# A change to a kernel

A Trainium2 kernel in raw Bass. Each change is traced through the code before it is run; then its result is given, and at the end why.

## The inputs

From the reference program:

~~~python
D_MODEL = 1024
BATCH = 1
SEQ = 256
DEPTH = 2
FOX_HEADS = 4
FOX_HEAD_DIM = 64
MOBA_HEADS = 4
MOBA_HEAD_DIM = 64
MOBA_BLOCK = 256
MOBA_TOPK = 3
MOBA_Q_CHUNK = 32
MLA_HEADS = 8
MLA_NOPE_DIM = 64
MLA_ROPE_DIM = 32
MLA_V_DIM = 64
MLA_Q_RANK = 256
MLA_KV_RANK = 128
ROPE_THETA = 10000.0
T5_BUCKETS = 32
T5_MAX_DISTANCE = 128
Q_BLOCK = 128
D_FF = -(-8 * D_MODEL // (3 * 256)) * 256
RMS_EPS = 1e-6
FOX_W = FOX_HEADS * FOX_HEAD_DIM
MOBA_W = MOBA_HEADS * MOBA_HEAD_DIM
MLA_W = MLA_HEADS * MLA_V_DIM
MIX_WIDTH = FOX_W + MOBA_W + MLA_W
IN_SIZES = (FOX_W, FOX_W, FOX_W, FOX_HEADS, MOBA_W, MOBA_W, MOBA_W, MLA_Q_RANK, MLA_KV_RANK, MLA_ROPE_DIM)
IN_WIDTH = 3 * FOX_W + FOX_HEADS + 3 * MOBA_W + MLA_Q_RANK + MLA_KV_RANK + MLA_ROPE_DIM
DEPTH_2 = 4
CHUNK = 64
N_MIXERS = 3
NORM_EPS = 1e-6
N_SUBLAYER_NORMS = 6
HG_EXPAND = 128
HG_HEADS = D_MODEL // HG_EXPAND
HG_F_DIM = HG_HEADS * HG_EXPAND
HG_V_DIM = D_MODEL // HG_HEADS
HG_BLOCK = 16
HG_MID = HG_BLOCK // 2
def setup_inputs(seed=0):
    out = dict(first_inputs(seed))
    for name, value in second_inputs(seed + 1).items():
        if name != "x":
            out[name + "_2"] = value
    return out
def setup_inputs(seed=0):
    import zlib
    import numpy as np
    out = dict(_drawn_inputs(seed))
    spreads = {}
    factors = {}
    for name, (base, spread) in spreads.items():
        noise = np.random.default_rng([zlib.crc32(name.encode()), seed]).standard_normal(out[name].shape)
        drawn = base * np.exp(spread * noise) if base else spread * noise
        out[name] = __import__('jax').numpy.asarray(drawn.astype(out[name].dtype))
    for name, factor in factors.items():
        out[name] = (out[name] * factor).astype(out[name].dtype)
    return out
~~~

## The kernel

This version passes the check below. Parts that the changes do not touch are left out, as marked.

~~~python
from contextlib import ExitStack, contextmanager
import numpy as np
import concourse.bass as bass
from concourse import mybir
F32 = mybir.dt.float32
F32R = mybir.dt.float32r
U32 = mybir.dt.uint32
ALU = mybir.AluOpType
ACT = mybir.ActivationFunctionType
AXX = mybir.AxisListType.X
P = 128
S = 256
NT = S // P
D = 1024
KD = D // P
# ... lines 16 to 19 left out
UNIT = 2080
RING = 3
EPS = 1e-6
NEG = -1e30
BIG = 3e38
HD = 64
IN_W = 1956
FOX_Q, FOX_K, FOX_V, MOBA_Q, MOBA_K, MOBA_V, C_Q, C_KV = 0, 256, 512, 772, 1028, 1284, 1540, 1796
ROPE = 32
# ... lines 29 to 32 left out
ADA_W = 2 * D
T5_W = 384
# ... lines 35 to 55 left out
def constants():
# ... lines 57 to 65 left out
    half = ROPE // 2
# ... lines 67 to 73 left out
    bucket = np.where(n < 16, n, np.minimum(large, 31))
# ... lines 75 to 88 left out
class Steps:
# ... lines 90 to 94 left out
    def step(self, name, sem=None, by=1):
        sem = sem or self.own
        key = sem.name
        self.count[key] = self.count.get(key, 0) + by
        if name:
            self.table[name] = (sem, self.count[key], tuple(i for i, _, _ in self.loops))
        return by
    def alias(self, other, name):
        self.table[other] = self.table[name]
    def sem_of(self, name):
        return self.table[name][0] if name in self.table else self.own
    def at(self, name, back=0):
        if name not in self.table:
            return 1
        sem, value, where = self.table[name]
        mine = {i: reg for i, reg, _ in self.loops}
        for i in where:
            if i not in mine:
                value += (self.trips[i] - 1) * self.per.get((i, sem.name), 0)
        if back:
            value -= back * self.per.get((self.loops[-1][0], sem.name), 0)
        for i in where:
            if i in mine:
                value = mine[i] * self.per.get((i, sem.name), 0) + value
        return value
    def units(self, value, which, ring=None):
        for i, reg, units in self.loops:
            value = reg * (16 * units[which] // ring if ring else units[which]) + value
        return value
# ... lines 124 to 129 left out
        before, r, n = dict(self.count), self.r, self.n
# ... lines 131 to 140 left out
def program(nc, A, out, table, per, trips):
    ctx = ExitStack()
    with ctx:
        def sb(name, shape, dt=F32):
            return ctx.enter_context(nc.sbuf_tensor(name, shape, dt))
        x = sb("x", [P, NT, D])
        xn = sb("xn", [P, NT, D])
        tmp = sb("tmp", [P, D])
        junk = sb("junk", [P, D], mybir.dt.bfloat16)
        raw = [sb(f"raw{i}", [P, UNIT]) for i in range(RING)]
# ... lines 151 to 154 left out
        a_hi = sb("a_hi", [P, 3, S], F32R)
        a_lo = sb("a_lo", [P, 3, S], F32R)
        ident = sb("ident", [P, P])
        ones = sb("ones", [P, P])
        stat = sb("stat", [P, 4, 8])
# ... lines 160 to 166 stand in the diff
            n = int(np.prod(shape))
            v = M[:, at[0]:at[0] + n]
            at[0] += n
            assert at[0] <= M.shape[1], at[0]
            names = "abcd"[:len(shape)]
            if len(shape) == 1:
                return v
            return v.rearrange(f"p ({' '.join(names)}) -> p {' '.join(names)}", **dict(zip(names[1:], shape[1:])))
# ... lines 175 to 181 stand in the diff
        B = [b[:, :] for b in B]
        def sem(name):
            return ctx.enter_context(nc.semaphore(name))
        tensor_step, scalar_step = sem("tensor_step"), sem("scalar_step")
        vector_step, gpsimd_step = sem("vector_step"), sem("gpsimd_step")
        unit_loaded = [sem(f"unit_loaded{i}") for i in range(RING)]
        job_loaded = [sem(f"job_loaded{i}") for i in range(RING)]
        job_summed = sem("job_summed")
# ... lines 190 to 196 stand in the diff
        nobody_waits = sem("nobody_waits")
        def steps(eng, own, start=()):
            return Steps(eng, own, nobody_waits, table, per, trips, start)
        skew = nc.dram_tensor("skew", (4, P * (T5_W + 1)), F32, kind="Internal").ap()
# ... lines 201 to 203 left out
        acc = m([ADA_W])
        tri = m([NT, S])
        causal = m([S])
        cs = m([2, NT, ROPE // 2])
        bforget = m([4])
        t5_bias = m([4, S])
        qf, kf, qm, km = m([4, S]), m([4, S]), m([2, S]), m([4, S])
        vfm = m([NT, 512])
        lat = m([NT, 420])
# ... lines 213 to 226 stand in the diff
        osb = xn
        at[0] = 0
# ... lines 229 to 245 left out
        at[0] = 0
# ... lines 247 to 256 left out
        lamrow = m([4, HD])
        lam2 = m([16])
        diff_row = m([S])
        do = xn
        at[0] = 0
        counts = m([4, S])
# ... lines 263 to 269 stand in the diff
            return w[r0:r0 + k * P, :].rearrange("(k p) n -> p k n", p=P)
        hgrn_units = [(g * D + c * CH) for c in range(4) for g in ((1, 0, 2, 3) if c else (2, 3, 1, 0))]
        def gains(p):
            if p[0] in "MF":
                a, b = {"M": (C_MIXA, C_MIXB), "F": (C_FFNA, C_FFNB)}[p[0]]
# ... lines 275 to 308 left out
        def _(sp):
# ... lines 310 to 319 left out
            def ada_unit(l, third, k):
                load(A["w_ada"][l][k * P:k * P + P, third * ADA_W:third * ADA_W + ADA_W], 1)
                st.n -= 1
# ... lines 323 to 326 left out
            def ffn(p, wgu, wdn):
                def jobs(place):
                    for n, (what, i) in enumerate(jobs_of(p).get(place, ()), job_number(p, place, 0) or 0):
# ... lines 330 to 334 left out
                        if what == "gate":
                            c = 2 * ADA_W + D
                            src = A["w_ada"][int(p[1])][2 * i * P:2 * i * P + 2 * P, c:c + D].rearrange("(k p) n -> p k n", p=P)
                            sp.dma_start(shape3(job_raw[slot], 2), src).then_inc(job_loaded[slot], 16)
                        else:
                            src = A["w_ada"][1][i * P:i * P + P, what * ADA_W:what * ADA_W + ADA_W]
# ... lines 341 to 367 left out
                    down(NCH - 2)
                down(NCH - 1)
# ... lines 370 to 377 stand in the diff
                           "q_f": cols(w_in, FOX_Q, CH), "k_f": cols(w_in, FOX_K, CH), "q_m": cols(w_in, MOBA_Q, CH),
                           "k_m": cols(w_in, MOBA_K, CH), "v_m": cols(w_in, MOBA_V, CH), "uq": wrows(A["w_uq"][l], 0, 2)}
                for e in MIX_LOADS[l]:
                    if e[0] == "m":
                        ada_unit(l, 1, int(e[1:]))
# ... lines 383 to 386 left out
                        load(w_ukv[:, c * 512:c * 512 + 512], 1)
                    elif e[:3] == "out":
# ... lines 389 to 394 stand in the diff
                if i % 3 == 0:
                    for c in hgrn_units:
                        load(cols(A["hgrn_w_in_2"][i // 3], c, CH))
                    out_rows(A["hgrn_w_out_2"][i // 3])
# ... lines 399 to 413 left out
        def _(pe):
# ... lines 415 to 518 left out
            def whole_input(p):
                for t in range(NT):
                    transposes(p, xn, t)
# ... lines 522 to 616 left out
            def mixer1(l):
# ... lines 618 to 622 left out
                def at(e):
                    st.r = first + MIX_LOADS[l].index(e)
# ... lines 625 to 630 left out
                for t in range(NT):
                    pe.wait_ge(vector_step, st.at(f"{p}.latn{t}"))
                    for k in range(3):
                        mm = pe.transpose(B[4 + (k // 2)][:, (k % 2) * S + t * P:(k % 2) * S + t * P + P],
                                          lat[:, t, k * P:k * P + P], ident[:, :])
                mm.then_inc(tensor_step, st.step(f"{p}.latT"))
                stationary_half(B[0], q_f, 1, f"{p}.q_f")
                pe.wait_ge(scalar_step, st.at(f"{p}.v_f.ev"))
                pe.wait_ge(vector_step, st.at(f"{p}.latT.h"))
                at("uq")
# ... lines 641 to 646 stand in the diff
                pe.wait_ge(scalar_step, st.at(f"{p}.q_f.ev"))
                at("ukv0")
                moving([[(B[0], 512)], [(B[4], 512)]], f"{p}.ukv0", 512, a_hi[:, 2:3, :], a_lo[:, 2:3, :], 1, 512)
# ... lines 650 to 778 left out
                pe.wait_ge(unit_split, st.at(f"{p}.acc2"))
# ... lines 780 to 787 left out
                pe.wait_ge(vector_step, st.at(f"{p}.ada2"))
            def sum_rows(name, src, banks):
# ... lines 790 to 798 stand in the diff
                    if c:
                        pe.wait_ge(st.sem_of(f"{p}.{e}{c - 1}.ev"), st.at(f"{p}.{e}{c - 1}.ev"))
# ... lines 801 to 805 left out
                def scores(c):
# ... lines 807 to 814 left out
                    for h in range(2):
                        for t in range(NT):
                            ts = slice(t * P, t * P + P)
# ... lines 818 to 827 left out
                    for i in range(4):
                        h, t = divmod(i, NT)
                        half = slice(i * P // 2, i * P // 2 + P // 2)
# ... lines 831 to 895 left out
            def diff(p):
                units = {}
                def half(e, c):
# ... lines 899 to 988 left out
            def pooling(p):
# ... lines 990 to 993 left out
                for g in POOL_ORDER:
# ... lines 995 to 1000 left out
                    if g != POOL_ORDER[-1]:
                        mm.then_inc(tensor_step, st.step(f"{p}o.tr{g}"))
                g = POOL_ORDER[-1]
                mm.then_inc(unit_multiplied, st.step(f"{p}o.tr{g}", unit_multiplied))
                for n in (0, 2):
                    pair = POOL_ORDER[n:n + 2]
                    into_y_pair(p, [f"{p}.out{v}" for v in pair],
# ... lines 1008 to 1014 stand in the diff
                mm.then_inc(tensor_step, st.step("t5.rows"))
            def columns(name, n, b, src):
# ... lines 1017 to 1042 stand in the diff
                    pe.wait_ge(vector_step, st.at("F0.post"))
                    pe.wait_ge(job_summed, st.at("M1.acc0"))
                    sum_columns("M1.cols0", acc_next, B[3])
# ... lines 1046 to 1051 left out
            pe.wait_ge(vector_step, st.at("M1.ada0"))
            mixer1(1)
            ffn("F1", gate_of_last)
            pe.wait_ge(vector_step, st.at("F1.post"))
# ... lines 1056 to 1060 left out
        def _(act):
# ... lines 1062 to 1068 left out
            def copy(out, in_, scale=1.0):
                return act.activation(out, in_, ACT.Copy, scale=scale)
# ... lines 1071 to 1103 left out
            def by_token(out, bank):
                for t in range(NT):
                    mm = act.activation(out[:, t, :], bank[:, t * CH:t * CH + CH], ACT.Identity, scale=stat[:, 2, t:t + 1])
                return mm
            def move_inverse(p, out, bank):
                act.wait_ge(tensor_step, st.at(f"{p}.inverse"))
                copy(out, bank[:, 0:S]).then_inc(scalar_step, st.step(f"{p}.inverse.ev"))
            def to_h(p, t, a=None, b=None):
# ... lines 1112 to 1117 stand in the diff
                                           scale=a(k), bias=b(k) if b else 0.0)
                    i.then_inc(scalar_step, st.step(f"{p}.hh{t}.{g}"))
            def ffn(p, lead, after=lambda c: None):
                def move_low(p, tag, which, banks):
                    for c in range(2):
                        mm = copy(low_part[:, c * S:c * S + S], B[banks[c]][:, S:2 * S])
                    mm.then_inc(scalar_step, st.step(f"{p}.{tag}.{which}_low"))
# ... lines 1125 to 1184 left out
            def mixer1(l):
# ... lines 1186 to 1213 left out
                for k in range(3):
                    i = act.activation(a_hi[:, k, :], B[4 + k // 2][:, (k % 2) * S:(k % 2) * S + S], ACT.Copy,
                                       scale=col[:, C_QLAT + k:C_QLAT + k + 1])
# ... lines 1217 to 1375 left out
            def diff(p):
# ... lines 1377 to 1386 left out
                def exponentials(j):
# ... lines 1388 to 1391 left out
                    for i in (2 * j, 2 * j + 1):
                        mm = act.activation(dp[:, i % 4, 0:w], dss[:, i % 4, 0:w], ACT.Exp, scale=-1.0,
                                            bias=dstat[:, 0, i:i + 1], accum_out=dstat[:, 1, i:i + 1])
# ... lines 1395 to 1401 left out
                def to_out(u):
# ... lines 1403 to 1405 left out
                    act.activation(o_hi[u], shape3(B[(7, 7, 0, 1)[u]], 2), ACT.Identity,
                                   scale=col[:, C_SUBS:C_SUBS + 1]).then_inc(scalar_step, st.step(f"{p}.ohh{u}"))
# ... lines 1408 to 1435 left out
            def pooling(p):
# ... lines 1437 to 1439 left out
                for u in POOL_ORDER:
                    hi(KD * CH)
                    act.wait_ge(unit_multiplied, st.at(f"{p}.p{u}"))
                    copy(pu[:, 2 * u:2 * u + 2, :], shape3(B[u], 2)).then_inc(scalar_step, st.step(f"{p}.p{u}.ev"))
# ... lines 1444 to 1447 left out
                for g in POOL_ORDER:
                    act.wait_ge(st.sem_of(f"{p}o.tr{g}"), st.at(f"{p}o.tr{g}"))
                    for k in (2 * g, 2 * g + 1):
                        i = act.activation(h_hi[:, k, :], B[g][:, (k % 2) * S:(k % 2) * S + S], ACT.Identity,
                                           scale=col[:, C_PSCALE + k:C_PSCALE + k + 1])
# ... lines 1453 to 1504 stand in the diff
            boundary("M0", "F0", "M0.x", LEAD)
            ffn("F0", LEAD, between_chunks)
            act.wait_ge(vector_step, st.at("M1.ada0"))
            boundary("F0", "M1", "F0.x", LEAD)
# ... lines 1509 to 1522 left out
        def _(dve):
# ... lines 1524 to 1533 left out
            def ts(o, i, a, b, op0=ALU.mult, op1=ALU.add):
                return dve.tensor_scalar(o, i, a, b, op0, op1) if b is not None else \
                    dve.tensor_scalar(o, i, a, None, op0)
            def tt(o, a, b, op):
                return dve.tensor_tensor(o, a, b, op)
            def spread(row, parts, k=2):
                return row[parts, :].unsqueeze(1).to_broadcast([parts.stop - parts.start, k, S])
            def pre(p, t):
                dve.wait_ge(gpsimd_step, st.at(f"{p}.rs{t}"))
                for g in range(2):
                    ts(xn[:, t, g * 512:g * 512 + 512], x[:, t, g * 512:g * 512 + 512], stat[:, 2, t:t + 1], None)\
                        .then_inc(vector_step, st.step(f"{p}.xn{t}.{g}"))
# ... lines 1546 to 1572 left out
            def to_h(p, t, a=None, b=None):
                a, b = gains(p) if a is None else (a, b)
                for g in range(2):
                    dve.wait_ge(scalar_step, st.at(f"{p}.hh{t}.{g}"))
                    part = lambda k: B[4 + 2 * t + k // 4][:, (k % 4) * P:(k % 4) * P + P]
                    if b:
                        for k in range(4 * g, 4 * g + 4):
                            ts(tmp[:, k * P:k * P + P], part(k), a(k), b(k))
                        dve.drain()
                    for k in range(4 * g, 4 * g + 4):
                        o, h = h_lo[:, k, t * P:t * P + P], h_hi[:, k, t * P:t * P + P].bitcast(F32)
                        if b:
                            i = dve.tensor_tensor(o, tmp[:, k * P:k * P + P], h, ALU.subtract)
                        else:
                            i = dve.scalar_tensor_tensor(o, part(k), a(k), h, ALU.mult, ALU.subtract)
                    i.then_inc(vector_step, st.step(f"{p}.h{t}.{g}"))
# ... lines 1589 to 1679 left out
            def mac(p, third, k, o):
                if k == 0:
                    dve.wait_ge(bias_loaded, st.at(f"{p}.bias{third}"))
                dve.wait_ge(unit_loaded[st.r % RING], st.units(16 * (st.r // RING + 1), 0, RING))
                dve.wait_ge(unit_split, st.units(st.r + RING, 0))
                dve.scalar_tensor_tensor(o, raw[st.r % RING][:, 0:ADA_W], col[:, C_C + k:C_C + k + 1], o,
                                                 ALU.mult, ALU.add).then_inc(unit_split, st.step(f"{p}.acc{third}", unit_split))
                st.r += 1
            def mac_half(p, i, o, bias):
                if bias and i == 0:
                    dve.wait_ge(bias_loaded, st.at(bias))
                dve.wait_ge(unit_loaded[st.r % RING], st.units(16 * (st.r // RING + 1), 0, RING))
                dve.wait_ge(unit_split, st.units(st.r + RING, 0))
                slot = raw[st.r % RING]
                dve.scalar_tensor_tensor(o, slot[:, 0:D], col[:, C_C + 2 * i:C_C + 2 * i + 1], o, ALU.mult, ALU.add)\
                    .then_inc(vector_step, st.step(f"{p}.even{i}"))
                dve.wait_ge(vector_step, st.at(f"{p}.even{i}"))
# ... lines 1697 to 1702 stand in the diff
                ts(col[:, C_MIXB:C_MIXB + KD], B[3][:, 0:KD], 1.0, None)
                dve.scalar_tensor_tensor(col[:, C_MIXA:C_MIXA + KD], B[3][:, KD:2 * KD], 1.0, col[:, C_MIX:C_MIX + KD],
                                         ALU.add, ALU.mult).then_inc(vector_step, st.step(f"M{l}.ada0"))
            def gate_gain(p, g, rows, gains):
                dve.wait_ge(tensor_step, st.at(rows))
                dve.wait_ge(st.sem_of(gains), st.at(gains))
                for c in range(2):
                    tt(g[:, c * 512:c * 512 + 512], g[:, c * 512:c * 512 + 512], B[(6, 7)[c] if p[0] == "M" else (2, 3)[c]], ALU.mult)\
                        .then_inc(vector_step, st.step(f"{p}.post"))
            def mixer1(l):
                p = f"M{l}"
                first = st.r - 2
                def at(e):
                    st.r = first + MIX_LOADS[l].index(e)
# ... lines 1717 to 1748 left out
                ts(qlat[:, 1, :, :].rearrange("p h d -> p (h d)")[:, 0:512], B[3], 1.0, None).then_inc(vector_step, st.step(f"{p}.uq.ev1"))
                lo_of("k_f")
                for c in range(2):
                    dve.wait_ge(unit_multiplied, st.at(f"{p}.ukv{c}"))
                    for t in range(NT):
                        v = B[[(0, 4), (5, 1)][c][t]].rearrange("p (h d) -> p h d", h=4)
                        ts(klat[:, t, 4 * c:4 * c + 4, 0:HD], v[:, :, 0:HD], 1.0, None)
                        ts(vc[:, t, c * CH:c * CH + CH].rearrange("p (h d) -> p h d", h=4), v[:, :, HD:P], 1.0, None).then_inc(vector_step, st.step(f"{p}.ukv{c}.ev"))
                lo_of("q_m")
# ... lines 1758 to 1763 stand in the diff
                    if j >= 3:
                        dve.wait_ge(tensor_step, st.at(f"{p}.t{j - 3}"))
                    for t in range(NT):
                        w, s = (t + 1) * P, 2 * j + t
                        bias = t5_bias[:, h, S - w:S] if kind == "moba" else causal[:, S - w:S]
# ... lines 1769 to 1773 left out
                def move_keys(g):
                    dve.wait_ge(tensor_step, st.at(f"{p}.ctk{g}"))
                    ts(kcT[0:MLA_QK, 2 * g:2 * g + 2, :], shape3(B[7][0:MLA_QK, :], 2), 1.0, None).then_inc(vector_step, st.step(f"{p}.ck{g}"))
# ... lines 1777 to 1857 left out
            def hgrn(p):
# ... lines 1859 to 1914 left out
                def masked(c):
# ... lines 1916 to 1923 left out
                    for n, (w, far) in enumerate(zip((16, 32, 64), regions)):
# ... lines 1925 to 1927 left out
                        shape = lambda v: v.rearrange("p (b j) -> p b j", j=w)
# ... lines 1929 to 2140 left out
            def lower_bounds():
# ... lines 2142 to 2148 left out
                dve.drain()
                for i in range(4):
                    tt(lb(i), lb(i), mx, ALU.mult)
                dve.drain()
                tt(sm, lb(0), lb(1), ALU.add)
                dve.drain()
                tt(sm, sm, lb(2), ALU.add)
                dve.drain()
                tt(sm, sm, lb(3), ALU.add)
                dve.drain()
                v = lambda i: col[:, C_LBV + 8 * i:C_LBV + 8 * i + 8]
                tt(v(0), lb(0), lb(0), ALU.subtract)
# ... lines 2161 to 2194 stand in the diff
            def gate_of_last(c):
                if c == 7:
                    gate_gain("F1", post[1], "F1.rows2", "F1.gain")
            mixer1(0)
            boundary("M0", "F0", 0, 1.0, LEAD)
# ... lines 2200 to 2213 left out
        def _(pool):
# ... lines 2215 to 2248 left out
            def acc_bias(third, l, o):
                pool.memset(o, 0.0).then_inc(gpsimd_step, st.step(f"M{l}.zero{third}"))
                pool.wait_ge(gpsimd_step, st.at(f"M{l}.zero{third}"))
                pool.dma_start(o[0:1, :], A["b_ada"][l:l + 1, third * ADA_W:third * ADA_W + ADA_W])\
                    .then_inc(bias_loaded, st.step(f"M{l}.bias{third}", bias_loaded, 16))
            def vec(t, l):
                return t[l:l + 1, :].rearrange("a (k p) -> (a k) p", p=P)
            def group_norm(p, kind):
# ... lines 2257 to 2264 left out
                pool.tensor_tensor(stat[:, 2, both], stat[:, 1, both], half_power[:, 0:2], ALU.pow)\
                    .then_inc(gpsimd_step, st.step(f"{p}.ors.{kind}"))
# ... lines 2267 to 2273 stand in the diff
                    st.apart()
                    pool.tensor_scalar(stat[:, 1, i0:4:2], stat[:, 0, i0:4:2], 1.0 / w, EPS, ALU.mult, ALU.add).then_inc(gpsimd_step, st.step(f"{p}.lms{n}"))
                pool.wait_ge(gpsimd_step, st.at(f"{p}.lmsk"))
                st.apart()
                pool.tensor_tensor(stat[:, 2, 0:4], stat[:, 1, 0:4], half_power[:, 0:4], ALU.pow).then_inc(gpsimd_step, st.step(f"{p}.rsl"))
                pool.wait_ge(scalar_step, st.at(f"{p}.gates.ev"))
                st.apart()
                pool.wait_ge(vectors_loaded, st.at(f"L{l}.loaded"))
                st.apart()
                pool.tensor_tensor(ft[:, 0], lat[:, :, 416:420], bforget.unsqueeze(1).to_broadcast([P, NT, 4]),
                                           ALU.add).then_inc(gpsimd_step, st.step(f"{p}.z"))
                pool.wait_ge(scalar_step, st.at(f"{p}.expz"))
                st.apart()
                pool.tensor_scalar(ft[:, 1], ft[:, 1], 1.0, None, ALU.add).then_inc(gpsimd_step, st.step(f"{p}.onez"))
# ... lines 2288 to 2291 left out
                st.apart()
                for h in range(2):
# ... lines 2294 to 2299 stand in the diff
                half = ROPE // 2
                for tag, v, heads in (("q", qlat, MLA_H), ("k", None, 1)):
                    if v is None:
                        x1 = lat[:, :, 384:384 + half]
                        x2 = lat[:, :, 384 + half:384 + ROPE]
# ... lines 2305 to 2364 left out
            def constants_for(i):
# ... lines 2366 to 2376 left out
                elif i == 1:
                    pool.dma_start(cdist, A["K_chunk_dist"])\
                        .then_inc(vectors_loaded, st.step(f"{p}.c0", vectors_loaded, 16))
                    pool.dma_start(lamrow.rearrange("p a b -> p (a b)"), A["diff_lambda_2"].rearrange("a b c -> a (b c)").to_broadcast([P, 4 * HD]))\
                        .then_inc(vectors_loaded, st.step(f"{p}.const", vectors_loaded, 16))
                    pool.memset(dk, 0.0).then_inc(gpsimd_step, st.step(f"{p}.zero"))
                else:
                    pool.dma_start(counts.rearrange("p a b -> p (a b)"), A["K_counts"])\
                        .then_inc(vectors_loaded, st.step(f"{p}.const", vectors_loaded, 16))
            def layer_vectors(l, name):
                for v, r, k in (("g_mix_pre", 0, 8), ("g_ffn_pre", 8, 8), ("g_group", 16, 8), ("g_q_lat", 24, 2),
                                ("g_kv_lat", 26, 1)):
                    pool.dma_start(rows[r:r + k, :], vec(A[v], l))\
# ... lines 2390 to 2419 stand in the diff
            pool.wait_ge(vector_step, st.at("F0.x1"))
            gain_row("F1", 1, 1)
            mixer1(1)
            boundary("M1", "F1")
            def post_gain(s):
# ... lines 2425 to 2427 left out
                pool.dma_start(post[s % 2][:, :], A["norm_gains_2"][i, 2 * j + 1:2 * j + 2, :].to_broadcast([P, D]))\
                    .then_inc(post_gain_loaded[s % 2], st.step(f"{names[s]}.post", post_gain_loaded[s % 2], 16))
# ... lines 2430 to 2444 left out
def kernel(**inputs):
# ... lines 2446 to 2449 left out
    def build(table, per, trips):
        nc = _bacc.Bacc("TRN2", target_bir_lowering=False, num_devices=1)
        A = {k[3:]: nc.dram_tensor(k, a.shape, mybir.dt.from_np(a.dtype), kind="ExternalInput").ap()
# ... lines 2453 to 2461 left out
~~~

## The check

Each version is built for the chip and then run in the instruction-level simulator with its race detector on. The run must end, and the outputs must be finite and agree with the reference within bounds. A version can fail by a data race, a semaphore race, a deadlock, NaN or inf, wrong values, a read of memory that it has not written, or a refusal by the build. The simulator fills memory that was never written with NaN and refuses most reads of bytes that still belong to an earlier tile. The race detector takes semaphore waits and drains, with what follows from them, as order. Queue order serves between TensorE's matmuls and transposes, except in the row-tile case below; on another engine it does not order a compute instruction's write after an earlier compute instruction's read, whatever the distance. It also counts as data races, when nothing orders them, two engines on one PSUM bank and 32-partition quadrant, reads included; two matmuls from different row tiles of one tiling mode into one bank and quadrant; and two Pool instructions in which different Q7 cores both read or both write the same 16 partitions, the cores being counted from each operand's start partition. A wait on an engine's compute instruction covers its earlier compute instructions. Most reads of SBUF or PSUM bytes last written under another tensor's name are refused, padding included.

## Change 1, to the kernel above

~~~diff
--- before.py
+++ after.py
@@ -160,7 +160,7 @@
         half_power = sb("half_power", [P, 8])
         post = [sb(f"post{i}", [P, D]) for i in range(2)]
         rows = sb("rows", [P, P])
-        col = sb("col", [P, 246])
+        col = sb("col", [P, 278])
         M = sb("M", [P, 19932])
         at = [0]
         def m(shape):
@@ -175,7 +175,7 @@
         C_MIX, C_FFN, C_GROUP, C_QLAT, C_KVLAT, C_C = 0, 8, 16, 24, 26, 27
         C_MIXA, C_MIXB, C_FFNA, C_FFNB = 40, 48, 56, 64
         C_SUB = 72
-        C_LB, C_GN, C_SUBLN, C_PSCALE, C_LBV, C_OML, C_SUBS = 168, 200, 202, 203, 212, 228, 244
+        C_LB, C_GN, C_SUBLN, C_PSCALE, C_LBV, C_OML, C_SUBS, C_BIAS, C_PART = 168, 200, 202, 203, 212, 228, 244, 246, 262
         B = [ctx.enter_context(nc.psum_tensor(f"B{i}", [P, 512], F32)) for i in range(4)]
         Yt = ctx.enter_context(nc.psum_tensor("Y", [P, NT, D], F32))
         B += [Yt[:, i // 2, (i % 2) * 512:(i % 2) * 512 + 512] for i in range(4)]
@@ -190,7 +190,9 @@
         unit_rounded = sem("unit_rounded")
         unit_split = sem("unit_split")
         unit_multiplied = sem("unit_multiplied")
-        c_loaded, inputs_loaded, gains_loaded = sem("c_loaded"), sem("inputs_loaded"), sem("gains_loaded")
+        c_loaded, t5_loaded, x_loaded, gains_loaded = sem("c_loaded"), sem("t5_loaded"), sem("x_loaded"), sem("gains_loaded")
+        early_loaded = [sem(f"early_loaded{i}") for i in range(5)]
+        early_summed, tables_loaded = sem("early_summed"), sem("tables_loaded")
         vectors_loaded, bias_loaded = sem("vectors_loaded"), sem("bias_loaded")
         post_gain_loaded = [sem(f"post_gain_loaded{i}") for i in range(2)]
         t5_moved, t5_returned, output_stored = sem("t5_moved"), sem("t5_returned"), sem("output_stored")
@@ -213,14 +215,14 @@
         logf = m([NT, P]); ft = m([2, NT, 4])
         acc_next = M[:, at[0]:at[0] + ADA_W]
         job_raw = []
+        early_raw = [M[:, at[0] + i * ADA_W:at[0] + i * ADA_W + ADA_W] for i in range(5)]
         qlat = m([NT, MLA_H, MLA_QK]); klat = m([NT, MLA_H, MLA_QK]); vc = m([NT, 512])
         rot = [xn[:, i // 2, 512 + (i % 2) * 256:768 + (i % 2) * 256] for i in range(4)]
         krot = m([NT, ROPE])
         job_raw += [M[:, at[0] + i * ADA_W:at[0] + i * ADA_W + ADA_W] for i in range(2)]
         qcT, kcT = m([MLA_H, S]), m([MLA_H, S])
-        bucket = kcT[:, 0:2, :].rearrange("p a b -> p (a b)")[:, 0:T5_W]
         t5_lhs = vfm[:, 0, :]
-        t5_rows = klat.rearrange("p a b c -> p (a b c)").rearrange("p (h j) -> p h j", h=4)
+        t5_rows = [post[i][:, 0:2 * T5_W].rearrange("p (h j) -> p h j", h=2) for i in range(2)]
         job_raw += [M[:, at[0]:at[0] + ADA_W]]
         ssb, pT = m([3, P + S]), m([2, P + S])
         stats = m([4, 32])
@@ -263,7 +265,12 @@
         pu = m([KD, S])
         ps_a = [m([2, S]) for _ in range(2)]
         ppT = m([KD, S])
-        rows_c, rows_v, rows_w = (tmp[:, i * P:i * P + P] for i in range(3))
+        rows_c, ident_c = tmp[:, 0:P], tmp[:, P:P + 8]
+        bucket = tmp[:, 3 * P:3 * P + T5_W]
+        rows_v, rows_w = (xn[:, 1, i * P:i * P + P] for i in range(2))
+        EARLY_DIRECT, EARLY_SUMMED = 3, (4, 5, 6, 7)
+        def half_columns(v, g):
+            return v.rearrange("p (a b) -> p a b", a=2)[:, :, g * (v.shape[1] // 4):(g + 1) * (v.shape[1] // 4)]
         def cols(w, c0, n):
             return w[:, c0:c0 + n].rearrange("(k p) n -> p k n", p=P)
         def wrows(w, r0, k):
@@ -370,8 +377,17 @@
             def out_rows(w, order=range(4)):
                 for u in order:
                     load(wrows(w, u * 2 * P, 2), 2)
-            for k in range(KD):
-                ada_unit(0, 0, k)
+            def early_unit(k):
+                i = k - EARLY_DIRECT
+                sp.dma_start(early_raw[i], A["w_ada"][0][k * P:k * P + P, 0:ADA_W]).then_inc(early_loaded[i], 16)
+            ada_unit(0, 0, 0)
+            early_unit(EARLY_DIRECT)
+            ada_unit(0, 0, 1)
+            ada_unit(0, 0, 2)
+            for t in range(NT):
+                sp.dma_start(x[:, t, :], A["x"][0, t * P:t * P + P, :]).then_inc(x_loaded, st.step("x.loaded", x_loaded, 16))
+            for k in EARLY_SUMMED:
+                early_unit(k)
             for l in range(LAYERS):
                 w_in, w_ukv, w_out = A["w_in"][l], A["w_ukv"][l], A["w_out"][l]
                 sources = {"c_q": cols(w_in, C_Q, CH), "c_kv": cols(w_in, IN_W - CH, CH), "v_f": cols(w_in, FOX_V, CH + 4),
@@ -389,6 +405,10 @@
                         load(wrows(w_out, int(e[3:]) * 2 * P, 2), 2)
                     else:
                         load(sources[e], 2 if e == "uq" else KD)
+                    if l == 0 and e == "v_f":
+                        for dst, src in ((tri.rearrange("p a b -> p (a b)"), A["K_tri"]), (cs[:, 0].rearrange("p a b -> p (a b)"), A["K_cos"]),
+                                         (cs[:, 1].rearrange("p a b -> p (a b)"), A["K_sin"]), (causal, A["K_causal"])):
+                            sp.dma_start(dst, src).then_inc(tables_loaded, st.step("tables", tables_loaded, 16))
                 ffn(f"F{l}", A["w_gate_up"][l], A["w_down"][l])
             for i in range(4):
                 ffn(f"{i}a", A["ffn1_w_in_2"][i], A["ffn1_w_out_2"][i])
@@ -641,6 +661,7 @@
                 moving([[(B[1], 512), (B[2][:, 0:256], 256)], [(B[3], 512), (B[2][:, 256:512], 256)]],
                        f"{p}.uq", 768, a_hi, a_lo, 2, 768)
                 pe.wait_ge(gpsimd_step, st.at(f"{p}.logf"))
+                pe.wait_ge(tables_loaded, st.at("tables"))
                 for t in range(NT):
                     mm = pe.matmul(B[6][:, 0:S], logf[:, t, :], tri[:, t, :], start=t == 0, stop=t == NT - 1)
                 mm.then_inc(tensor_step, st.step(f"{p}.F"))
@@ -790,9 +811,9 @@
                 for c, b in enumerate(banks):
                     mm = pe.matmul(B[b], ones[:, :], src[:, c * 512:c * 512 + 512], start=True, stop=True)
                 mm.then_inc(tensor_step, st.step(name))
-            def sum_columns(name, src, o):
-                for k in range(src.shape[1] // P):
-                    mm = pe.matmul(o[:, k:k + 1], src[:, k * P:k * P + P], ones[:, 0:1], start=True, stop=True)
+            def sum_columns(name, src, o, by=ones[:, 0:1], which=None):
+                for k in range(src.shape[1] // P) if which is None else which:
+                    mm = pe.matmul(o[:, k:k + 1], src[:, k * P:k * P + P], by, start=True, stop=True)
                 mm.then_inc(tensor_step, st.step(name))
             def hgrn(p):
                 def stationary_unit(u, e, c):
@@ -1008,7 +1029,8 @@
                                 [(h_hi[:, 2 * v:2 * v + 2, :], h_lo[:, 2 * v:2 * v + 2, :]) for v in pair], n == 0, n == 2,
                                 lambda t, i: None if t else pe.wait_ge(vector_step, st.at(f"{p}o.h{pair[i]}")))
             def bias_rows():
-                pe.wait_ge(vector_step, st.at("t5.lhs"))
+                pe.wait_ge(gpsimd_step, st.at("t5.lhs"))
+                pe.wait_ge(t5_loaded, st.at("t5.loaded"))
                 for h in range(4):
                     mm = pe.matmul(B[h][:, 0:T5_W], t5_lhs[0:33, h * P:h * P + P], bucket[0:33, :],
                                    start=True, stop=True)
@@ -1017,26 +1039,37 @@
                 pe.wait_ge(st.sem_of(f"{name}.loaded"), st.at(f"{name}.loaded"))
                 st.apart()
                 pe.transpose(B[b][:, 0:n], src[0:n, :], ident[0:n, 0:n]).then_inc(tensor_step, st.step(f"{name}.T"))
-            columns("c", 8, 4, rows_c)
-            pe.wait_ge(inputs_loaded, st.at("const.loaded"))
+            pe.wait_ge(c_loaded, st.at("c.loaded"))
+            pe.transpose(B[4][:, 0:8], rows_c[0:8, :], ident_c[0:8, 0:8]).then_inc(tensor_step, st.step("c.T"))
+            pe.wait_ge(scalar_step, st.at("c.col"))
+            pe.wait_ge(early_loaded[0], 16)
+            sum_columns("M0.direct", early_raw[0], B[3], col[:, C_C + EARLY_DIRECT:C_C + EARLY_DIRECT + 1])
+            pe.wait_ge(t5_loaded, st.at("t5.loaded"))
+            columns("L0", 43, 2, rows)
+            pe.wait_ge(vector_step, st.at("M0.part.1"))
             bias_rows()
-            pe.wait_ge(scalar_step, st.at("c.col"))
-            whole_input("M0")
+            for t in range(NT):
+                pe.wait_ge(scalar_step, st.at(f"M0.xn{t}"))
+                for k in range(KD):
+                    mm = pe.transpose(B[4 + 2 * t + k // 4][:, (k % 4) * P:(k % 4) * P + P], xn[:, t, k * P:k * P + P], ident[:, :])
+                    if k % 4 == 3:
+                        mm.then_inc(tensor_step, st.step(f"M0.tr{t}.{k // 4}"))
             pe.wait_ge(scalar_step, st.at("t5.ev"))
-            columns("L0", 27, 2, rows)
-            columns("V", 96, 0, rows_v)
-            columns("W", 43, 1, rows_w)
             pe.wait_ge(gpsimd_step, st.at("zeros"))
-            st.r += KD
-            pe.wait_ge(unit_split, st.at("M0.acc0"))
-            sum_columns("M0.cols0", acc, B[3])
-            pe.wait_ge(vector_step, st.at("M0.ada0"))
-            pe.wait_ge(scalar_step, st.at("W.col"))
+            st.r += RING
+            for g in range(2):
+                pe.wait_ge(early_summed, len(EARLY_SUMMED) + g)
+                sum_columns(f"M0.cols0.{g}", acc, B[2], which=[k + 4 * g for k in (0, 1, 2, 3, 8, 9, 10, 11)])
+            pe.wait_ge(vector_step, st.at("M0.ada0.1"))
             def between_chunks(c):
                 if c == 1:
                     columns("L1", 27, 2, rows)
+                elif c == 2:
+                    columns("V", 96, 3, rows_v)
+                    pe.wait_ge(scalar_step, st.at("L1.col"))
+                    columns("W", 43, 2, rows_w)
                 elif c == 4:
-                    pe.wait_ge(scalar_step, st.at("L1.col"))
+                    pe.wait_ge(scalar_step, st.at("W.col"))
                     pe.wait_ge(job_summed, st.at("F0.acc2"))
                     sum_rows("F0.rows2", acc[:, D:2 * D], (2, 3))
                 elif c == 8:
@@ -1112,6 +1145,8 @@
                 a, b = gains(p) if a is None else (a, b)
                 for g in range(2):
                     act.wait_ge(tensor_step, st.at(f"{p}.tr{t}.{g}"))
+                    if p == "M0":
+                        act.wait_ge(vector_step, st.at(f"M0.ada0.{g}"))
                     for k in range(4 * g, 4 * g + 4):
                         i = act.activation(h_hi[:, k, t * P:t * P + P],
                                            B[4 + 2 * t + k // 4][:, (k % 4) * P:(k % 4) * P + P], ACT.Identity,
@@ -1453,52 +1488,43 @@
                     i.then_inc(scalar_step, st.step(f"{p}o.hh{g}"))
                 hi(2 * D)
                 rest_out()
-            for dst, src in ((rows_c[0:8, :], A["c"].rearrange("a (k p) -> (a k) p", p=P)), (ident[:, :], A["K_ident"])):
+            for dst, src in ((rows_c[0:8, :], A["c"].rearrange("a (k p) -> (a k) p", p=P)), (ident_c[0:8, :], A["K_ident"][0:8, 0:8])):
                 act.dma_start(dst, src).then_inc(c_loaded, st.step("c.loaded", c_loaded, 16))
-            for dst, src in ((lat[0:32, 0, 0:4], A["t5_table"]), (bucket, A["K_bucket"]), (x[:, 0, :], A["x"][0, 0:P, :]), (x[:, 1, :], A["x"][0, P:S, :])):
-                act.dma_start(dst, src).then_inc(inputs_loaded, st.step("const.loaded", inputs_loaded, 16))
+            for dst, src in ((lat[0:32, 0, 0:4], A["t5_table"]), (ident[:, :], A["K_ident"]), (bucket[0:33, :], A["K_bucket"][0:33, :])):
+                act.dma_start(dst, src).then_inc(t5_loaded, st.step("t5.loaded", t5_loaded, 16))
             act.wait_ge(tensor_step, st.at("c.T"))
             act.activation(col[:, C_C:C_C + KD], B[4][:, 0:KD], ACT.Silu).then_inc(scalar_step, st.step("c.col"))
-            for dst, src in ((causal, A["K_causal"]), (tri.rearrange("p a b -> p (a b)"), A["K_tri"]),
-                             (cs[:, 0].rearrange("p a b -> p (a b)"), A["K_cos"]),
-                             (cs[:, 1].rearrange("p a b -> p (a b)"), A["K_sin"])):
-                act.dma_start(dst, src).then_inc(gains_loaded, st.step("W.loaded", gains_loaded, 16))
-            for i in range(4):
-                for j in range(3):
-                    act.dma_start(rows_v[(3 * i + j) * 8:(3 * i + j) * 8 + 8, :],
-                                  A["norm_gains_2"][i, 2 * j:2 * j + 1, :].rearrange("a (k p) -> (a k) p", p=P))\
-                        .then_inc(gains_loaded, st.step("W.loaded", gains_loaded, 16))
-            for v, r, k in (("hgrn_lb_raw_2", 0, 32), ("hgrn_gnorm_2", 32, 2), ("diff_subln_2", 34, 1),
-                            ("pool_scale_2", 35, 8)):
-                act.dma_start(rows_w[r:r + k, :], A[v].rearrange("a (k p) -> (a k) p", p=P))\
-                    .then_inc(gains_loaded, st.step("W.loaded", gains_loaded, 16))
-            st.alias("V.loaded", "W.loaded")
-            act.wait_ge(inputs_loaded, st.at("const.loaded"))
+            act.wait_ge(tensor_step, st.at("L0.T"))
+            copy(col[:, 0:27], B[2][:, 0:27])
+            copy(col[:, C_BIAS:C_BIAS + 2 * KD], B[2][:, 27:43]).then_inc(scalar_step, st.step("L0.col"))
+            act.wait_ge(x_loaded, st.at("x.loaded"))
             for t in range(NT):
                 square(f"M0.sq{t}", t, x[:, t, :])
+            for t in range(NT):
+                act.wait_ge(gpsimd_step, st.at(f"M0.rs{t}"))
+                act.activation(xn[:, t, :], x[:, t, :], ACT.Identity, scale=stat[:, 2, t:t + 1]).then_inc(scalar_step, st.step(f"M0.xn{t}"))
             act.wait_ge(tensor_step, st.at("t5.rows"))
             for h in range(4):
-                copy(t5_rows[:, h, :], B[h][:, 0:T5_W]).then_inc(scalar_step, st.step("t5.ev"))
+                copy(t5_rows[h // 2][:, h % 2, :], B[h][:, 0:T5_W]).then_inc(scalar_step, st.step("t5.ev"))
             act.wait_ge(scalar_step, st.at("t5.ev"))
-            act.dma_start(skew.rearrange("h (p j) -> p h j", j=T5_W + 1)[:, :, 0:T5_W], t5_rows)\
-                .then_inc(t5_moved, st.step("t5.out", t5_moved, 16))
-            act.wait_ge(tensor_step, st.at("L0.T"))
-            copy(col[:, 0:27], B[2][:, 0:27]).then_inc(scalar_step, st.step("L0.col"))
-            act.wait_ge(tensor_step, st.at("V.T"))
-            copy(col[:, C_SUB:C_SUB + 96], B[0][:, 0:96]).then_inc(scalar_step, st.step("V.col"))
-            act.wait_ge(tensor_step, st.at("W.T"))
-            copy(col[:, C_LB:C_LB + 43], B[1][:, 0:43]).then_inc(scalar_step, st.step("W.col"))
-            st.r += KD
+            for i in range(2):
+                act.dma_start(skew[2 * i:2 * i + 2].rearrange("h (p j) -> p h j", j=T5_W + 1)[:, :, 0:T5_W], t5_rows[i])\
+                    .then_inc(t5_moved, st.step("t5.out", t5_moved, 16))
+            st.r += RING
             hi(LEAD)
+            to_h("M0", 0)
             hi(LEAD)
-            act.wait_ge(vector_step, st.at("M0.ada0"))
-            for t in range(NT):
-                to_h("M0", t)
+            to_h("M0", 1)
             def between_chunks(c):
                 if c == 1:
                     act.wait_ge(tensor_step, st.at("L1.T"))
                     copy(col[:, 0:27], B[2][:, 0:27]).then_inc(scalar_step, st.step("L1.col"))
-                elif c == 3:
+                elif c == 2:
+                    act.wait_ge(tensor_step, st.at("V.T"))
+                    copy(col[:, C_SUB:C_SUB + 96], B[3][:, 0:96]).then_inc(scalar_step, st.step("V.col"))
+                    act.wait_ge(tensor_step, st.at("W.T"))
+                    copy(col[:, C_LB:C_LB + 43], B[2][:, 0:43]).then_inc(scalar_step, st.step("W.col"))
+                elif c == 4:
                     act.wait_ge(vector_step, st.at("lb.in"))
                     act.activation(col[:, C_LB:C_LB + 32], col[:, C_LB:C_LB + 32], ACT.Exp).then_inc(scalar_step, st.step("lb.exp"))
             mixer1(0)
@@ -1697,6 +1723,41 @@
                 dve.scalar_tensor_tensor(o, slot[:, D:2 * D], col[:, C_C + 2 * i + 1:C_C + 2 * i + 2], o, ALU.mult, ALU.add)\
                     .then_inc(unit_split, st.step(f"{p}.acc2", unit_split))
                 st.r += 1
+            def first_mac(k):
+                dve.wait_ge(unit_loaded[st.r % RING], st.units(16 * (st.r // RING + 1), 0, RING))
+                dve.wait_ge(unit_split, st.units(st.r + RING, 0))
+                v, c = raw[st.r % RING][:, 0:ADA_W], col[:, C_C + k:C_C + k + 1]
+                i = dve.scalar_tensor_tensor(acc, v, c, acc, ALU.mult, ALU.add) if k else ts(acc, v, c, None)
+                i.then_inc(unit_split, st.step("M0.ring", unit_split))
+                st.r += 1
+            def early_mac(i):
+                k = EARLY_SUMMED[i]
+                dve.wait_ge(early_loaded[k - EARLY_DIRECT], 16)
+                if i:
+                    dve.wait_ge(early_summed, i)
+                else:
+                    dve.wait_ge(unit_split, st.at("M0.ring"))
+                v, c = early_raw[k - EARLY_DIRECT], col[:, C_C + k:C_C + k + 1]
+                if i < len(EARLY_SUMMED) - 1:
+                    dve.scalar_tensor_tensor(acc, v, c, acc, ALU.mult, ALU.add).then_inc(early_summed, 1)
+                else:
+                    for g in range(2):
+                        o = half_columns(acc, g)
+                        dve.scalar_tensor_tensor(o, half_columns(v, g), c, o, ALU.mult, ALU.add).then_inc(early_summed, 1)
+            def direct_part():
+                dve.wait_ge(scalar_step, st.at("L0.col"))
+                dve.wait_ge(tensor_step, st.at("M0.direct"))
+                tt(col[:, C_PART:C_PART + KD], B[3][:, 0:KD], col[:, C_BIAS:C_BIAS + KD], ALU.add).then_inc(vector_step, st.step("M0.part.0"))
+                dve.scalar_tensor_tensor(col[:, C_PART + KD:C_PART + 2 * KD], B[3][:, KD:2 * KD], 1.0,
+                                         col[:, C_BIAS + KD:C_BIAS + 2 * KD], ALU.add, ALU.add).then_inc(vector_step, st.step("M0.part.1"))
+            def first_half_modulation(g):
+                dve.wait_ge(vector_step, st.at("M0.part.1"))
+                dve.wait_ge(tensor_step, st.at(f"M0.cols0.{g}"))
+                s = lambda c: slice(c + 4 * g, c + 4 * g + 4)
+                tt(col[:, s(C_PART + KD)], B[2][:, s(KD)], col[:, s(C_PART + KD)], ALU.add)
+                tt(col[:, s(C_MIXB)], B[2][:, s(0)], col[:, s(C_PART)], ALU.add)
+                dve.drain()
+                tt(col[:, s(C_MIXA)], col[:, s(C_PART + KD)], col[:, s(C_MIX)], ALU.mult).then_inc(vector_step, st.step(f"M0.ada0.{g}"))
             def first_modulation(l):
                 dve.wait_ge(scalar_step, st.at(f"L{l}.col"))
                 dve.wait_ge(tensor_step, st.at(f"M{l}.cols0"))
@@ -1758,6 +1819,7 @@
                 dve.wait_ge(unit_multiplied, st.at(f"{p}.k_f"))
                 heads(kf, B[3], f"{p}.k_f.ev")
                 dve.wait_ge(t5_returned, st.at("t5.bias"))
+                dve.wait_ge(tables_loaded, st.at("tables"))
                 def maxima(j):
                     kind, h = HEADS[j]
                     dve.wait_ge(tensor_step, st.at(f"{p}.s{j}"))
@@ -2161,34 +2223,23 @@
                 tt(v(1), sm, lb(0), ALU.subtract)
                 dve.drain()
                 ts(col[:, C_OML:C_OML + 16], col[:, C_LBV:C_LBV + 16], -1.0, 1.0)
-            dve.wait_ge(gpsimd_step, st.at("zeros"))
-            for v, even, odd in ((qf, 96, 32), (kf, HD, 0)):
-                dve.memset(v[even:even + 1, 0:4:2, :], 1.0)
-                dve.memset(v[odd:odd + 1, 1:4:2, :], 1.0).then_inc(vector_step, st.step("ones"))
             dve.wait_ge(scalar_step, st.at("c.col"))
-            for k in range(2):
-                mac("M0", 0, k, acc)
-            dve.wait_ge(inputs_loaded, st.at("const.loaded"))
-            for h in range(4):
-                ts(t5_lhs[0:32, h * P:h * P + P], lat[0:32, 0, h:h + 1].to_broadcast([32, P]), 1.0, None)
-            dve.memset(t5_lhs[32:33, :], NEG).then_inc(vector_step, st.step("t5.lhs"))
-            for k in range(2, 4):
-                mac("M0", 0, k, acc)
-            for t in range(NT):
-                pre("M0", t)
-            for k in range(4, KD):
-                mac("M0", 0, k, acc)
+            for k in range(RING):
+                first_mac(k)
+            direct_part()
+            for i in range(len(EARLY_SUMMED)):
+                early_mac(i)
+            first_half_modulation(0)
+            first_half_modulation(1)
             lo(LEAD)
+            to_h("M0", 0)
             lo(LEAD)
-            first_modulation(0)
-            for t in range(NT):
-                to_h("M0", t)
+            to_h("M0", 1)
             def between_chunks(c):
-                if c == 2:
+                if c == 3:
                     lower_bounds_in()
-                elif c == 4:
+                elif c == 5:
                     lower_bounds()
-                elif c == 5:
                     gate_gain("F0", post[1], "F0.rows2", "F0.gain")
                 elif c == 9:
                     first_modulation(1)
@@ -2267,7 +2318,7 @@
             def mixer1(l):
                 p = f"M{l}"
                 if l == 0:
-                    pool.wait_ge(tensor_step, st.at("M0.cols0"))
+                    pool.wait_ge(tensor_step, st.at("M0.cols0.1"))
                     acc_bias(1, 0, acc)
                 for n, i0, w in (("q", 0, CH), ("k", 1, P)):
                     pool.wait_ge(scalar_step, st.at(f"{p}.sqk1"))
@@ -2294,6 +2345,7 @@
                     c = SUM_ROWS[h]
                     pool.tensor_tensor(logf[:, :, c:c + 33:32], ft[:, 0, :, h:4:2], ft[:, 1, :, h:4:2], ALU.subtract)\
                         .then_inc(gpsimd_step, st.step(f"{p}.logf"))
+                pool.wait_ge(tables_loaded, st.at("tables"))
                 for e in ("uq.ev", "uq.ev1", "ukv1.ev"):
                     pool.wait_ge(st.sem_of(f"{p}.{e}"), st.at(f"{p}.{e}"))
                     st.apart()
@@ -2390,30 +2442,56 @@
                         .then_inc(vectors_loaded, st.step(f"{name}.{v}", vectors_loaded, 16))
                 pool.dma_start(bforget, A["b_forget"][l:l + 1, :].to_broadcast([P, 4]))\
                     .then_inc(vectors_loaded, st.step(f"{name}.loaded", vectors_loaded, 16))
-            acc_bias(0, 0, acc)
-            pool.memset(half_power[:, :], -0.5).then_inc(gpsimd_step, st.step("half"))
-            pool.memset(ones[:, :], 1.0)
-            pool.memset(logf, 0.0)
-            pool.memset(qf, 0.0)
-            pool.memset(kf, 0.0)
-            pool.memset(km, 0.0).then_inc(gpsimd_step, st.step("zeros"))
+            pool.memset(half_power[:, :], -0.5)
+            pool.memset(ones[:, :], 1.0).then_inc(gpsimd_step, st.step("half"))
+            pool.dma_start(rows[27:43, :], A["b_ada"][0:1, 0:ADA_W].rearrange("a (k p) -> (a k) p", p=P))\
+                .then_inc(vectors_loaded, st.step("L0.bias", vectors_loaded, 16))
             layer_vectors(0, "L0")
+            pool.wait_ge(gpsimd_step, st.at("half"))
+            pool.memset(t5_lhs[32:33, :], NEG).then_inc(gpsimd_step, st.step("t5.masked"))
+            pool.wait_ge(t5_loaded, st.at("t5.loaded"))
+            pool.wait_ge(gpsimd_step, st.at("t5.masked"))
+            for h in range(4):
+                d = pool.tensor_copy(t5_lhs[0:32, h * P:h * P + P], lat[0:32, 0, h:h + 1].to_broadcast([32, P]))
+            d.then_inc(gpsimd_step, st.step("t5.lhs"))
+            pool.wait_ge(gpsimd_step, st.at("t5.lhs"))
             def gain_row(name, g, l):
                 v = A["g_mix_post" if name[0] == "M" else "g_ffn_post"]
                 pool.dma_start(post[g][:, :], v[l:l + 1, :].to_broadcast([P, D]))\
                     .then_inc(post_gain_loaded[g], st.step(f"{name}.gain", post_gain_loaded[g], 16))
-            gain_row("M0", 0, 0)
-            gain_row("F0", 1, 0)
             boundary(None, "M0")
+            pool.memset(logf, 0.0)
+            pool.memset(qf, 0.0)
+            pool.memset(kf, 0.0)
+            pool.memset(km, 0.0).then_inc(gpsimd_step, st.step("zeros.all"))
+            pool.wait_ge(gpsimd_step, st.at("zeros.all"))
+            for v, even, odd in ((qf, 96, 32), (kf, HD, 0)):
+                pool.memset(v[even:even + 1, 0:4:2, :], 1.0)
+                d = pool.memset(v[odd:odd + 1, 1:4:2, :], 1.0)
+            d.then_inc(gpsimd_step, st.step("zeros"))
+            pool.wait_ge(gpsimd_step, st.at("zeros"))
             pool.wait_ge(t5_moved, st.at("t5.out"))
             pool.dma_start(t5_bias, skew[:, 0:P * T5_W].rearrange("h (p j) -> p h j", j=T5_W)[:, :, P - 1:P - 1 + S])\
                 .then_inc(t5_returned, st.step("t5.bias", t5_returned, 16))
+            gain_row("M0", 0, 0)
+            gain_row("F0", 1, 0)
             mixer1(0)
             boundary("M0", "F0")
             pool.wait_ge(vector_step, st.at("M0.x1"))
             gain_row("M1", 0, 1)
             acc_bias(0, 1, acc_next)
             layer_vectors(1, "L1")
+            pool.wait_ge(tensor_step, st.at("F0.tr1.1"))
+            for i in range(4):
+                for j in range(3):
+                    pool.dma_start(rows_v[(3 * i + j) * 8:(3 * i + j) * 8 + 8, :],
+                                   A["norm_gains_2"][i, 2 * j:2 * j + 1, :].rearrange("a (k p) -> (a k) p", p=P))\
+                        .then_inc(gains_loaded, st.step("W.loaded", gains_loaded, 16))
+            for v, r, k in (("hgrn_lb_raw_2", 0, 32), ("hgrn_gnorm_2", 32, 2), ("diff_subln_2", 34, 1),
+                            ("pool_scale_2", 35, 8)):
+                pool.dma_start(rows_w[r:r + k, :], A[v].rearrange("a (k p) -> (a k) p", p=P))\
+                    .then_inc(gains_loaded, st.step("W.loaded", gains_loaded, 16))
+            st.alias("V.loaded", "W.loaded")
             pool.wait_ge(tensor_step, st.at("F0.rows2"))
             acc_bias(1, 1, acc)
             boundary("F0", "M1")
~~~

### Trace

1. Hunks in order.
- `col` 246→278; `C_BIAS`=246, `C_PART`=262.
- New semaphores `t5_loaded`, `x_loaded`, `early_loaded[0..4]`, `early_summed`, `tables_loaded`.
- `early_raw[0..4]` are views of `M` from the `qlat` offset; `t5_rows` moves to `post[0..1]`; `bucket`, `ident_c` move into `tmp`; `rows_v`, `rows_w` into `xn[:, 1]`.
- SP: ring units k=0..2, early units k=3..7, `x`, and the tables after `v_f`.
- PE: waits on `tables`; `sum_columns` gains `by`, `which`; new prologue on B4, B3, B2, B0..3, B4..7, B2; V and W move to chunk 2.
- ACT: `to_h` waits per half; new prologue; V, W copies at chunk 2; `lb.exp` at chunk 4.
- DVE: `first_mac`, `early_mac`, `direct_part`, `first_half_modulation`; lower bounds move to chunks 3 and 5.
- Pool: T5 copies, memsets of ones, bias rows 27..42, gain rows later, V/W loads.

2. `early_raw` bounds. The offset before `acc_next` is 2048+512+256+64+4+1024+3584+1024+840+256+16 = 9628. Five units of 2048 end at 19868, below 19932. They cover `qlat` to `pT`, not `acc`, `tri`, `cs`, `causal`, `lat`, `logf`, `vfm`. Each slot has its own semaphore and one DMA, so `wait_ge(early_loaded[i], 16)` means landed. All accesses are under the name `M`.

3. Ring counting. SP issues three `ada_unit`s, r=0,1,2; PE and ACT add `RING`=3; DVE runs `first_mac` three times. `first_mac(k)` waits `unit_loaded[k]` ≥ 16 and `unit_split` ≥ k+3, the same values as the former `mac`. Each trip adds 1, so trip k+1 follows trip k, and `M0.ring` names the last value. Trip 0 writes `acc` with `ts`, so the removed `acc_bias(0, 0, acc)` leaves no unwritten read.

4. `early_summed`. i=0 (k=4) waits `M0.ring` and gives 1; i=1 waits 1, gives 2; i=2 waits 2, gives 3; i=3 (k=7) waits 3 and gives 4, 5 for the halves. Half g=0 is columns 0:512 and 1024:1536, that is blocks 0..3 and 8..11; PE waits 4+0 and reads exactly `which` = 0..3, 8..11. For g=1 it waits 5 and reads 4..7, 12..15. One engine increments in order, so the counts are unambiguous. k=3 goes through `M0.direct` into B3[:, 0:16]; all eight k and the bias are counted once.

5. PSUM in the prologue.
- B4: `c.T` → ACT Silu → PE waits `c.col` before transposes rewrite it.
- B3: DVE `direct_part` waits `M0.direct`; `bias_rows` rewrites B3 after `M0.part.1`.
- B2: ACT copies of L0 end at `L0.col`, which DVE waits before `M0.part.1`, which PE waits before `bias_rows`.
- B0..3: ACT copies end at `t5.ev`, which PE waits before `M0.cols0.0`.

6. B2 during the two halves: can PE's second half meet DVE's first? PE issues `sum_columns("M0.cols0.0", acc, B[2], ...)` after `early_summed` ≥ 4, then `sum_columns("M0.cols0.1", acc, B[2], ...)` after `early_summed` ≥ 5 and nothing else. These write B2 columns 4..7 and 12..15, partitions 0..127. DVE, after `early_mac(3)`, enters `first_half_modulation(0)`: it waits `M0.part.1` and `dve.wait_ge(tensor_step, st.at(f"M0.cols0.{g}"))` with g=0, then reads `B[2][:, s(KD)]` = columns 8..11 and `B[2][:, s(0)]` = columns 0..3.
 - DVE read after PE's second half? Its wait value is that of `M0.cols0.0`; the drain comes after the reads and orders only DVE work. No.
 - PE's second half after the DVE read? The count 5 is raised by `early_mac(3)`, which precedes those reads. PE's next wait on `vector_step`, `M0.ada0.1`, stands after both `sum_columns` calls. No.
 - `B[2]` is one `[P, 512]` fp32 tensor, one bank, and both sides cover all four quadrants. The Trainium skill, "PSUM — Partial Sum Buffer", states that two engines on one bank and quadrant collide even on disjoint columns, and that guards go by bank and quadrant rather than by address. All lines involved are printed. This is an unordered pair of a TensorE write and a VectorE read, which the check counts as a data race whatever the timing.

7. `first_half_modulation` otherwise. `C_PART` is written by `direct_part` and covered by the wait on `M0.part.1`; the drain separates the write of `C_PART + KD` from its read. `col[:, C_MIX]` comes from `L0.col`. One PSUM input per instruction. ACT reads `C_MIXA`, `C_MIXB` for half g after `M0.ada0.{g}`. The value is (1 + bias + sums) × gain, as in `first_modulation`.

8. `tmp` reuse. DVE `to_h("M0", 0)` writes `tmp[:, 0:1024]` over `rows_c`, `ident_c`, `bucket`. It waits `hh0.g`, which follows `M0.tr0.g`, a PE instruction later than `c.T` and `bias_rows`, so those reads are covered. `bucket[0:33]` is loaded and only rows 0..32 are read; PE waits the full `t5.loaded` = 48, which also covers `ident`.

9. `post` as `t5_rows`. 2×384 = 768 ≤ 1024 columns. ACT writes them, waits `t5.ev`, issues two DMAs; Pool waits `t5.out` = 32 before the read-back and before `gain_row("M0")` and `gain_row("F0")` overwrite `post`.

10. `xn` and `stat`. ACT now writes `xn[:, t]` after `M0.rs{t}`; PE waits `M0.xn{t}`. `x.loaded` resolves to 32, both tiles. `square` and Pool's `boundary` are left out. DVE no longer waits on the `x` load itself; its later use lies behind ACT steps that follow that wait.

11. Pool work. `lat[0:32, 0, 0:4]` is read after `t5.loaded`; the copies write partitions 0..31, the memset partition 32, with waits between. `half_power` and `ones` end at `half`, waited on Pool and carried to PE by `t5.lhs`. The ones rows follow `zeros.all`; PE waits `zeros`. The four one-row memsets on `qf` and `kf` have no wait between them: starts 96, 32, 64, 0, each pair on a different 16-partition group, and pairs of different tensors use different bytes. Whether the builder takes these memsets is not shown; the starts are quadrant starts. The removed DVE wait on `zeros` is replaced by the path through PE.

12. Tables. SP loads `tri`, `cs`, `causal` on `tables_loaded`, total 64; PE, DVE and Pool each wait before their printed reads.

13. Chunk 2. Pool loads `rows_v`, `rows_w` into `xn[:, 1, 0:256]` after `F0.tr1.1`. PE: V into B3, W into B2 after `L1.col`; `F0.rows2` into B2, B3 after `W.col`, which covers `V.col`. The use of B2, B3 and `xn` inside `ffn`, and `lower_bounds_in`, are left out. `lb.in` at DVE chunk 3, `lb.exp` at ACT chunk 4, `lower_bounds` at chunk 5 run in a consistent order.

14. Deadlock in the prologue? PE: `c.col`, `early_loaded[0]`, `L0.loaded`, `M0.part.1`, `t5.lhs`, `M0.xn`, `t5.ev`, `zeros`. ACT's `M0.xn` needs Pool's `M0.rs`, which needs ACT's squares and follows `t5.lhs`; none needs a later PE step. `zeros` precedes Pool's wait on `t5.out`. No cycle appears in the printed lines.

15. Weighing. The counts, values and aliases close. The one fault found is step 6: PE's `M0.cols0.1` matmuls and DVE's reads in `first_half_modulation(0)` share bank B2 with no order either way, on every schedule, and in the prologue before the unseen chunk-2 code. The forecast is a failure by a PSUM bank data race.

Verdict before the run: it fails with a data race (chance of passing: 7 in 100).

### Result

The version failed with a data race.

~~~text
PsumBankConflict: PSUM bank conflict (core 0): DVE READ(B2) and the earlier PE WRITE(B2) both use PSUM bank 2, partitions 0-31, and nothing orders them: the earlier instruction is PE instruction #54 and engine DVE is only synchronized with PE instructions through #46.
Prior Instruction I-1052 :  PE Matmult out=[dt.float32@B2_set+15:[[512, 128], [1, 1]]] in=[dt.float32@ones_set:[[128, 128], [1, 1]], dt.float32@M_set+1920:[[19932, 128], [1, 128]]] start_tensor_calc=True stop_tensor_calc=True tile_size=(128, 128) tile_position=(0, 0)  update:S[tensor_step]++1
Current Instruction I-15772 : DVE TensorTensor wait:S[tensor_step]>=9 out=[dt.float32@col_set+270:[[278, 128], [1, 4]]] in=[dt.float32@B2_set+8:[[512, 128], [1, 4]], dt.float32@col_set+270:[[278, 128], [1, 4]]] op=AluOpType.add 
  Fil
~~~

## Trying a fix

Step 6 found this fault. PE matmul #54, into `B2` column 15, belongs to `M0.cols0.1`; DVE's `B2` read from column 8 waits only for `tensor_step` 9, through PE #46. A separate bank for the second half keeps the overlap; `B3` is free after `t5.ev`.

~~~diff
--- before.py
+++ after.py
@@ -1060,5 +1060,5 @@
             for g in range(2):
                 pe.wait_ge(early_summed, len(EARLY_SUMMED) + g)
-                sum_columns(f"M0.cols0.{g}", acc, B[2], which=[k + 4 * g for k in (0, 1, 2, 3, 8, 9, 10, 11)])
+                sum_columns(f"M0.cols0.{g}", acc, B[2 + g], which=[k + 4 * g for k in (0, 1, 2, 3, 8, 9, 10, 11)])
             pe.wait_ge(vector_step, st.at("M0.ada0.1"))
             def between_chunks(c):
@@ -1755,6 +1755,6 @@
                 dve.wait_ge(tensor_step, st.at(f"M0.cols0.{g}"))
                 s = lambda c: slice(c + 4 * g, c + 4 * g + 4)
-                tt(col[:, s(C_PART + KD)], B[2][:, s(KD)], col[:, s(C_PART + KD)], ALU.add)
-                tt(col[:, s(C_MIXB)], B[2][:, s(0)], col[:, s(C_PART)], ALU.add)
+                tt(col[:, s(C_PART + KD)], B[2 + g][:, s(KD)], col[:, s(C_PART + KD)], ALU.add)
+                tt(col[:, s(C_MIXB)], B[2 + g][:, s(0)], col[:, s(C_PART)], ALU.add)
                 dve.drain()
                 tt(col[:, s(C_MIXA)], col[:, s(C_PART + KD)], col[:, s(C_MIX)], ALU.mult).then_inc(vector_step, st.step(f"M0.ada0.{g}"))
~~~

PE's second half now writes B3 while DVE reads the first half from B2. DVE's `direct_part` read of B3 ends before `M0.part.1`, and ACT's T5 copies before `t5.ev`; PE waits for both. PE waits for `M0.ada0.1` before the mixer, which covers both DVE reads. No count or space changes. The remaining risk is a later fault hidden by this one, likely around the moved loads in the left-out `ffn` code. Chance of passing: 70 in 100.

The patched version passed the check.

The run confirms the cause and shows no second fault behind it; the patched version was not run on a chip. The patch cures the fault: the two halves use `B[2]` and `B[3]`, so no wait is added and the overlap that the change sought stays. Its price is one more bank occupied until `M0.ada0.1`. All three edits are needed together, and no other printed place needs mending.

## Why change 1 failed

The rule comes from the check and from the Trainium skill, "PSUM — Partial Sum Buffer": two engines on one PSUM bank and quadrant must be ordered. Before the change, a single `M0.cols0` covered all sixteen columns before DVE read them.

A run on a chip would go wrong where the accesses overlap in time: the page reports a `PSUM_COLLISION` error and wrong read data for this pairing.

The trace in hindsight. Step 6 decided it and named the reported pair.

Step 2 says the early units "cover `qlat` to `pT`". With 8 heads of width 96, `pT` ends at 9628 + 10176 = 19804, so the units, ending at 19868, also cover the first 64 columns of `stats`.

Steps 10 and 13 rested on left-out lines (`square`, `boundary`, `ffn`, `lower_bounds_in`), and step 11 left open whether the builder takes the one-row Pool memsets. The patched version keeps all of these unchanged and passed, which settles them for the check.

To carry over. When a PSUM result is split into halves so that a reader starts on the first while TensorE writes the second, check that the halves lie in different banks or quadrants, or that a wait orders the second write against the read; disjoint columns are not enough.
